# A change to a kernel

A Trainium2 kernel in Tile for eight cores. Each change is traced through the code before it is run; then its result is given, and at the end why.

## The inputs

From the reference program:

~~~python
D_MODEL = 1024
BATCH = 1
SEQ = 512
DEPTH = 1
ATTN_HEADS = 8
HEAD_DIM = 64
ATTN_WIDTH = ATTN_HEADS * HEAD_DIM
CONV_WIDTH = D_MODEL - ATTN_WIDTH
CONV_KERNEL = 31
D_FF = 2816
FFN_KERNEL = 3
BLOCK_Q = 128
IN_WIDTH = 3 * ATTN_WIDTH + 2 * CONV_WIDTH
EPS = 1e-6
MIX_WIDTH = D_MODEL
HG_HEADS = 4
HG_DK = 128
HG_DV = 128
HG_KEY_WIDTH = HG_HEADS * HG_DK
HG_VAL_WIDTH = HG_HEADS * HG_DV
HG_CHUNK = 64
ATT_HEADS = 8
ATT_KV_HEADS = 2
ATT_GROUP = ATT_HEADS // ATT_KV_HEADS
ATT_HD = 64
ATT_Q_WIDTH = ATT_HEADS * ATT_HD
ATT_KV_WIDTH = ATT_KV_HEADS * ATT_HD
WINDOW = 128
ATT_BLOCK = 128
HG_COLS = 2 * HG_KEY_WIDTH + 2 * HG_VAL_WIDTH
ATT_COLS = ATT_Q_WIDTH + 2 * ATT_KV_WIDTH
IN_COLS = HG_COLS + ATT_COLS
CONV_W = 3
_drawn_inputs = setup_float32
def setup_float32(seed=0):
    out = dict(first_inputs(seed))
    for name, value in second_inputs(seed + 1).items():
        if name != "x":
            out[name + "_2"] = value
    return out
def setup_float32(seed=0):
    import zlib
    import numpy as np
    out = dict(_drawn_inputs(seed))
    spreads = {}
    factors = {'norm1_g': 3.983,
     'q_norm_g': 8.0,
     'k_norm_g': 8.0,
     'conv_dw_b': 4.268,
     'conv_ln_g': 5.813,
     'conv_ln_b': 8.0,
     'norm2_g': 4.181,
     'ffn_dw_b': 8.0,
     'norm_mix_w_2': 3.323,
     'b_attn_2': 47.008,
     'hg_norm_w_2': 18.988,
     'sinks_2': 64.0,
     'norm_ffn_w_2': 12.406,
     'conv_b_2': 17.893,
     'final_norm_w_2': 22.957}
    for name, (base, spread) in spreads.items():
        noise = np.random.default_rng([zlib.crc32(name.encode()), seed]).standard_normal(out[name].shape)
        drawn = base * np.exp(spread * noise) if base else spread * noise
        out[name] = __import__('jax').numpy.asarray(drawn.astype(out[name].dtype))
    for name, factor in factors.items():
        out[name] = (out[name] * factor).astype(out[name].dtype)
    return out
def setup_inputs():
    return {k: jnp.asarray(v).astype(jnp.bfloat16) for k, v in setup_float32(0).items()}
~~~

## The kernel

This version passes the check below. Parts that the changes do not touch are left out, as marked.

~~~python
from contextlib import ExitStack
import concourse.bass as bass
from concourse import mybir
BF = mybir.dt.bfloat16
F32 = mybir.dt.float32
HF = mybir.dt.float16
ALU = mybir.AluOpType
ACTF = mybir.ActivationFunctionType
AX = mybir.AxisListType
ENG = mybir.EngineType
GROUPS = [list(range(8))]
EPS = 1e-6
NEG = -1.0e9
ALL8 = ("core_a", "core_b", "hbm")
TW = (128, 128, 96)
LO = slice(0, 64)
HI = slice(64, 128)
def input_shard_spec():
    return {
        "conv_dw_w": (None, None, ALL8),
        "conv_dw_b": (None, ALL8),
        "conv_ln_g": (None, ALL8),
# ... lines 23 to 33 left out
def _dump(name, ap):
    pass
def kernel(tc, ins, outs):
    with tc.manual_schedule(engines={ENG.Activation, ENG.PE, ENG.DVE}):
        _body(tc, ins, outs)
def _body(tc, ins, outs):
# ... lines 40 to 42 left out
    vec = nc.vector
    pool = nc.gpsimd
    mm = nc.tensor.matmul
    def exchange(*pairs, **kw):
        with tc.collective(replica_groups=GROUPS, shared_outs=[d for d, _ in pairs], sems=len(pairs)) as cc:
            incs = [cc.remote_dma_broadcast_einops(d, s, remote_sem=m, **kw) for (d, s), m in zip(pairs, cc.sems)]
            for (d, _), m, inc in zip(pairs, cc.sems, incs):
                cc.wait_inc(m, inc, acquire=[d])
    def all_gather(*pairs):
        exchange(*pairs, repeat="R p f -> S p R f")
    def all_to_all(dst, src):
        exchange((dst, src), rearrange="R p S f -> S p R f")
    def after(dma, ins):
        tc.add_manual_dep(dma.ins, ins.ins.name,
                          mybir.DependencyInfo(mybir.DependencyClass.Sync, mybir.DependencyReason.DATA), reason="weights behind the exchange")
# ... lines 58 to 64 left out
    ):
        def bank(name):
            return pm.tile([128, 512], F32, name=name, tag="mm")
        def small(name):
            return pq.tile([128, 512], F32, name=name, tag="sm")
        def tbank(name, dt):
            return ptp.tile([128, 1024], dt, name=name, tag="tp")
        ph1 = ExitStack()
        w1 = ph1.enter_context(tc.sbuf_pool(name="w1", bufs=1))
        x_sb = w1.tile([128, 4, 1024], BF, name="x_sb")
# ... lines 75 to 77 left out
        pid = nc.sync.partition_id()
# ... lines 79 to 82 left out
        vta = cst.tile([128, 128], BF, name="vta")
        vec.memset(vta[:], 0.0)
        vtb = cst.tile([128, 128], BF, name="vtb")
# ... lines 86 to 95 left out
        win = wts.tile([128, 8, 320], BF, name="win")
# ... lines 97 to 100 left out
        sp = nc.sync.dma_start
        half = bass.ds(cg * 512, 512)
        vtc = cst.tile([3, 128], BF, name="vtc")
# ... lines 104 to 106 left out
        xo = wk.tile([128, 512], BF, name="xo")
        sp(out=xo[:], in_=ins["x"][0][bass.ds(rg * 128, 128), half])
        for i, nm in enumerate(("norm2_g", "norm_mix_w_2", "norm_ffn_w_2")):
            sp(out=vtb[4 * i:4 * i + 4, :], in_=rows(ins[nm][0][half]))
        sp(out=vtb[12:16, :], in_=rows(ins["final_norm_w_2"][half]))
# ... lines 112 to 116 left out
        sp(out=vtb[72:74, :], in_=ins["lb_logits_2"][:, :])
        sp(out=vtb[74:75, 64:128], in_=ins["hg_norm_w_2"][:, :])
        sp(out=vtb[75:76, 0:64], in_=ins["b_attn_2"][:, bass.ds(pid * 64, 64)])
        sp(out=vtb[75:76, 64:128], in_=ins["b_attn_2"][:, bass.ds(kv * 64 + 512, 64)])
        bv = cst.tile([1, 64], BF, name="bv")
        sp(out=bv[:], in_=ins["b_attn_2"][:, bass.ds(kv * 64 + 640, 64)])
        sink_b = cst.tile([128, 1], BF, name="sink_b")
        sp(out=sink_b[:], in_=ins["sinks_2"][0:1, 0:1].broadcast_to([128, 1]))
        wout = wts.tile([128, 8, 512], BF, name="wout", tag="wout")
        sp(out=wout[LO, :, :], in_=ins["w_out"][0][0:512, half].rearrange("(r p) c -> p r c", p=64))
        sp(out=wout[HI, :, :], in_=ins["w_out"][0][512:1024, half].rearrange("(r p) c -> p r c", p=64))
        wup = wts.tile([128, 8, 704], BF, name="wup", tag="wup")
        for i in range(2):
            sp(out=wup[:, :, i * 352:(i + 1) * 352],
               in_=ins["w_up"][0, :, bass.ds(pid * 352 + i * 2816, 352)].rearrange("(k p) c -> p k c", p=128))
        def load_down(t, src, j, gate):
            w = TW[j]
            d = sp(out=t[0:w, :, j, :], in_=src[:, half].rearrange("(r q) c -> q r c", q=352)[j * 128:j * 128 + w, :, :])
            if gate is not None:
                after(d, gate)
        wdown = wts.tile([128, 8, 3, 512], BF, name="wdown", tag="wdown")
        identf = cst.tile([128, 128], F32, name="identf")
# ... lines 139 to 141 left out
        mhalf = cst.tile([128, 4], F32, name="mhalf")
        pool.memset(mhalf[:], -0.5)
        wz = cst.tile([128, 512], BF, name="wz")
        vec.memset(wz[:], 0.0)
        onesf = cst.tile([128, 128], F32, name="onesf")
        vec.memset(onesf[:], 1.0)
        ones = cst.tile([128, 128], BF, name="ones")
        vec.memset(ones[:], 1.0)
        bd = cst.tile([128, 128], BF, name="bd")
# ... lines 151 to 153 left out
        hind = cst.tile([128, 2], F32, name="hind")
# ... lines 155 to 157 left out
        eps_t = cst.tile([128, 1], F32, name="eps_t")
        vec.memset(eps_t[:], EPS)
        ident = cst.tile([128, 128], BF, name="ident")
        vec.tensor_copy(ident[:], identf[:])
        identh = cst.tile([128, 128], HF, name="identh")
        vec.tensor_copy(identh[:], identf[:])
        idst = cst.tile([128, 64], F32, name="idst")
        vec.tensor_copy(idst[LO, :], identf[LO, 0:64])
        vec.tensor_copy(idst[HI, :], identf[HI, 64:128])
        zer = cst.tile([128, 512], F32, name="zer")
        vec.memset(zer[:], 0.0)
        cpad = w1.tile([128, 544], HF, name="cpad")
        vec.memset(cpad[:], 0.0)
        msk1 = cst.tile([128, 128], BF, name="msk1")
# ... lines 172 to 174 left out
        msk2 = cst.tile([128, 256], BF, name="msk2")
# ... lines 176 to 180 left out
        tri = cst.tile([128, 128], F32, name="tri")
# ... lines 182 to 185 left out
        def warm(n):
            ps = small("warm")
            for _ in range(n):
                mm(ps[:], lhsT=wz[:, 0:128], rhs=wz[:], start=True, stop=True)
        warm(15)
        va = cst.tile([128, 128], F32, name="va")
        tpa = small("tpa")[:].bitcast(BF)
        tpx = {}
        def x_transpose(k):
            tpx[k] = tp = (tbank("tpx", BF)[:] if k % 3 == 0 else bank("tpx")[:].bitcast(BF))
            for t in range(4):
                nc.tensor.transpose(tp[:, t * 128:(t + 1) * 128], x_sb[:, t, k * 128:(k + 1) * 128], ident[:])
# ... lines 198 to 201 left out
        ssq = w1.tile([128, 4], F32, name="ssq")
        junk = w1.tile([128, 1024], BF, name="junk", tag="sg", bufs=2)
        junk2 = w1.tile([128, 1024], BF, name="junk2", tag="sg", bufs=2)
# ... lines 205 to 208 left out
        vec.tensor_copy(va[:], tpa[:, 0:128])
        def rsqrt(o, i, scale):
            act(o, i, ACTF.Ln, scale=scale, bias=eps_t[:])
            act(o, o, ACTF.Exp, scale=-0.5)
        def spread(cols, name, src=None):
            n = cols.shape[1]
            dg = wk.tile([128, n, 128], F32, name=name + "_dg", tag="dg", bufs=2)
            vec.tensor_tensor(dg[:], identf[:].unsqueeze(1).broadcast_to([128, n, 128]),
                              cols.unsqueeze(2).broadcast_to([128, n, 128]), ALU.mult)
            return dg[:].rearrange("p t r -> p (t r)")
        xg = w1.tile([128, 8, 512], HF, name="xg")
        ab_ps = bank("ab_ps")
        rstd1 = w1.tile([128, 4], F32, name="rstd1")
        rbp = small("rbp")
        rb1 = w1.tile([128, 512], F32, name="rb1")
# ... lines 224 to 239 left out
        cdg = w1.tile([128, 16, 64], BF, name="cdg")
        pool.tensor_tensor(cdg[:], idst[:].unsqueeze(1).broadcast_to([128, 16, 64]),
                           va[:, 10:26].unsqueeze(2).broadcast_to([128, 16, 64]), ALU.mult)
        def row_rstd(ss, name):
            r = wk.tile([128, 4], F32, name=name)
            pool.tensor_scalar(r[:], ss, 1.0 / 1024, EPS, ALU.mult, ALU.add)
            pool.tensor_tensor(r[:], r[:], mhalf[:], ALU.pow)
            return r
# ... lines 248 to 250 left out
        ab = w1.tile([128, 512], F32, name="ab")
        vec.tensor_tensor(ab[:], ab_ps[:], rb1[:], ALU.mult)
        def sigmoid_exp(o, i):
            act(o, i, ACTF.Exp, scale=-1.0)
            act(o, o, ACTF.Ln, bias=1.0)
            act(o, o, ACTF.Exp, scale=-1.0)
        sgb = w1.tile([64, 512], F32, name="sgb")
        sigmoid_exp(sgb[:], ab[HI, :])
        qk = w1.tile([128, 512], F32, name="qk")
# ... lines 260 to 267 left out
        qks = w1.tile([128, 512], BF, name="qks")
        act(qks[:], qk[:], ACTF.Square)
        qss = small("qss")
        mm(qss[:], lhsT=bd[:], rhs=qks[:], start=True, stop=True)
        qr = w1.tile([128, 512], F32, name="qr")
# ... lines 273 to 275 left out
        v1 = w1.tile([128, 4, 64], HF, name="v1")
        vec.tensor_tensor(v1[:], v_ps[:, 0:256].rearrange("p (t c) -> p t c", t=4),
                          rstd1[:].unsqueeze(2).broadcast_to([128, 4, 64]), ALU.mult)
        qkn = w1.tile([128, 512], HF, name="qkn")
        vec.scalar_tensor_tensor(qkn[:], qk[:], va[:, 8:9], qr[:], ALU.mult, ALU.mult)
        qT = qkn[LO, :]
        kT = w1.tile([64, 512], HF, name="kT")
        vec.tensor_copy(kT[:], qkn[HI, :])
        vc = cst.tile([128, 3], F32, name="vc")
        tpc = tbank("tpc", BF)
        nc.tensor.transpose(tpc[:, 0:3], vtc[:], ident[0:3, 0:3])
        vec.tensor_copy(vc[:], tpc[:, 0:3])
        cv_ps = bank("cv_ps")
        for i in range(16):
            for h in range(2):
                mm(cv_ps[h * 64:h * 64 + 64, 0:256], lhsT=cdg[:, i, :], rhs=cpad[:, 2 * i + h * 256:2 * i + h * 256 + 256],
                   start=(i == 0), stop=(i == 15))
        cvo = w1.tile([128, 256], F32, name="cvo")
        act(cvo[:], cv_ps[:, 0:256], ACTF.Identity, bias=vc[:, 0:1])
        csq = w1.tile([128, 256], F32, name="csq")
        pool.tensor_tensor(csq[:], cvo[:], cvo[:], ALU.mult)
        zs = {}
        def z_block(i):
            w = 128 * (i + 1)
            z = bank("z")
            mm(z[:, 0:w], lhsT=qT[:, i * 128:(i + 1) * 128], rhs=kT[:, 0:w], start=True, stop=False)
            mm(z[:, w - 128:w], lhsT=ident[:], rhs=msk1[:], start=False, stop=True)
            zs[i] = z
        aws = {}
        def sb_scan(i):
            w = 128 * (i + 1)
            sg = w1.tile([128, 512], F32, name="sg", tag="sg", bufs=2)
            act(sg[:, 0:w], zs[i][:, 0:w], ACTF.Sigmoid, scale=-0.125)
            pr = w1.tile([128, 513], F32, name="pr", tag="pr", bufs=3)
            pool.memset(pr[:, w:w + 1], 1.0)
            vec.tensor_tensor_scan(pr[:, 0:w][:, ::-1], sg[:, 0:w][:, ::-1], zer[:, 0:w], 1.0, ALU.mult, ALU.add)
            prs[i] = pr
        def sb_diff(i, eng):
            w = 128 * (i + 1)
            aws[i] = aw = w1.tile([128, 512], HF, name="aw", tag="aw", bufs=3)
            eng.tensor_tensor(aw[:, 0:w], prs[i][:, 1:w + 1], prs[i][:, 0:w], ALU.subtract)
        prs = {}
        at_ps = bank("at_ps")
        def av_block(i):
            w = 128 * (i + 1)
            tp = tbank("tpw", HF)
            for j in range(i + 1):
                nc.tensor.transpose(tp[:, j * 128:(j + 1) * 128], aws[i][:, j * 128:(j + 1) * 128], identh[:])
            awT = w1.tile([128, 512], HF, name="awT", tag="awT", bufs=2)
            act(awT[:, 0:w], tp[:, 0:w], ACTF.Copy)
            warm(1)
            for j in range(i + 1):
                mm(at_ps[LO, i * 128:(i + 1) * 128], lhsT=v1[:, j, :], rhs=awT[:, j * 128:(j + 1) * 128],
                   start=(j == 0), stop=(j == i))
        z_block(3)
        st_ps = small("st_ps")
        for c in range(2):
            mm(st_ps[:, c:4:2], lhsT=cvo[:, c * 128:(c + 1) * 128], rhs=hind[:], start=True, stop=True)
            mm(st_ps[:, 4 + c:8:2], lhsT=csq[:, c * 128:(c + 1) * 128], rhs=hind[:], start=True, stop=True)
        st = w1.tile([128, 8], F32, name="st")
        vec.tensor_copy(st[:], st_ps[:, 0:8])
        st_all = w1.tile([128, 8, 8], F32, name="st_all")
        all_gather((st_all[:], st[:]))
        sb_scan(3)
        sb_diff(3, pool)
        z_block(2)
        sb_scan(2)
        sb_diff(2, pool)
        z_block(1)
        sb_scan(1)
        z_block(0)
        ms = w1.tile([128, 8], F32, name="ms")
        got_stats = vec.tensor_reduce(ms[:], st_all[:].rearrange("p r c -> p c r"), axis=AX.X, op=ALU.add)
        load_down(wdown, ins["w_down"][0], 0, got_stats)
        load_down(wdown, ins["w_down"][0], 1, got_stats)
        msq = w1.tile([128, 4], F32, name="msq")
        vec.tensor_scalar(ms[:], ms[:], 1.0 / 512, None, ALU.mult)
        vec.tensor_tensor(msq[:], ms[:, 0:4], ms[:, 0:4], ALU.mult)
        vec.tensor_tensor(msq[:], ms[:, 4:8], msq[:], ALU.subtract)
        vec.tensor_scalar(msq[:], msq[:], 0.0, EPS, ALU.max, ALU.add)
        lrs = w1.tile([128, 4], F32, name="lrs")
        pool.tensor_tensor(lrs[:], msq[:], mhalf[:], ALU.pow)
        lgm = spread(ms[:, 0:4], "lgm")
        sb_diff(1, vec)
        av_block(3)
        ln_ps = bank("ln_ps")
        def ln_spread(s, lg):
            for h in range(2):
                mm(ln_ps[h * 64:h * 64 + 64, s * 256:(s + 1) * 256], lhsT=onesf[:, 0:64], rhs=lg[:, h * 256:(h + 1) * 256], start=True, stop=True)
        ln_spread(0, lgm)
        lgr = spread(lrs[:], "lgr")
        sb_scan(0)
        sb_diff(0, vec)
        av_block(2)
        ln_spread(1, lgr)
        av_block(1)
        av_block(0)
        lx = w1.tile([128, 256], F32, name="lx")
        vec.tensor_tensor(lx[:], cvo[:], ln_ps[:, 0:256], ALU.subtract)
        vec.tensor_tensor(lx[:], lx[:], ln_ps[:, 256:512], ALU.mult)
        sgc = w1.tile([128, 256], F32, name="sgc")
        act(sgc[:], lx[:], ACTF.Sigmoid, scale=vc[:, 1:2], bias=vc[:, 2:3])
        vec.tensor_scalar(lx[:], lx[:], vc[:, 1:2], vc[:, 2:3], ALU.mult, ALU.add)
        pay1 = wk.tile([128, 8, 128], HF, name="pay1")
        p1 = pay1[:].rearrange("p (r s) t -> p r s t", s=2)
        a4 = at_ps[LO, :].rearrange("p (r t) -> p r t", r=4)
        act(p1[LO, :, 0, :], a4, ACTF.Copy)
        for h in range(2):
# ... lines 384 to 389 left out
        mx = wk.tile([128, 8, 128], HF, name="mx1")
        all_to_all(mx[:], pay1[:])
        def scaled(xt, gcol, name):
            t = wk.tile([128, 4, 128], F32, name=name, tag="xresg", bufs=2)
            for k in range(4):
                act(t[:, k, :], xt[:, k, :], ACTF.Copy, scale=vb[:, gcol + k:gcol + k + 1])
            return t
        vb = cst.tile([128, 128], F32, name="vb")
# ... lines 398 to 400 left out
        xoT = wk.tile([128, 4, 128], F32, name="xoT", tag="xres", bufs=3)
        tpo = tbank("tpo", BF)
        for k in range(4):
            nc.tensor.transpose(tpo[:, k * 128:(k + 1) * 128], xo[:, k * 128:(k + 1) * 128], ident[:])
        act(xoT[:].rearrange("p k t -> p (k t)"), tpo[:, 0:512], ACTF.Copy)
        xog = scaled(xoT, 0, "xog")
        nc.scalar.preload_act_table_set("silu_and_others")
        warm(6)
        def residual(bk, res, resg, gcol, name, dt, final=False):
            xn = wk.tile([128, 4, 128], F32, name=name, tag="xres", bufs=3)
            sq = wk.tile([128, 4, 128], BF, name=name + "_sq", tag="n_sq")
            ss = small(name + "_ss")
            pays, evs = [], []
            for h in range(2):
                pays.append(wk.tile([128, 128 + h], F32, name=name + "_p%d" % h, tag="n_p%d" % h))
                evs.append(wk.tile([128, 8, 128 + h], F32, name=name + "_e%d" % h, tag="n_e%d" % h, bufs=2))
            p16 = [t[:].bitcast(dt) for t in pays]
            def pay(h):
                for k in range(2):
                    vec.scalar_tensor_tensor(p16[h][:, k * 128:(k + 1) * 128], bk[h][:, k * 128:(k + 1) * 128],
                                             vb[:, gcol + 2 * h + k:gcol + 2 * h + k + 1], resg[:, 2 * h + k, :], ALU.mult, ALU.add)
            def plain(h):
                vec.tensor_tensor(xn[:, 2 * h:2 * h + 2, :], bk[h][:, 0:256].rearrange("p (k t) -> p k t", k=2), res[:, 2 * h:2 * h + 2, :], ALU.add)
                act(sq[:, 2 * h:2 * h + 2, :], xn[:, 2 * h:2 * h + 2, :], ACTF.Square)
                for k in range(2):
                    mm(ss[:, 0:1], lhsT=sq[:, 2 * h + k, :], rhs=ones[:, 0:1], start=(h + k == 0), stop=(h + k == 2))
            warm(2)
            pay(0)
            plain(0)
            plain(1)
            pay(1)
            vec.tensor_copy(pays[1][:, 128:129], ss[:, 0:1])
            all_gather((evs[0][:], pays[0][:]), (evs[1][:], pays[1][:]))
            return xn, [t[:].bitcast(dt) for t in evs], evs[1][:, :, 128]
        def row_sums(sv, name):
            s4 = wk.tile([128, 4], F32, name=name + "_s4")
            vec.tensor_tensor(s4[:], sv[:, 0:8:2], sv[:, 1:8:2], ALU.add)
            return row_rstd(s4[:], name + "_rs")
        def hblk(evs, n):
            h, c, k = n // 4, (n // 2) % 2, n % 2
            return c * 4 + h * 2 + k, evs[h][:, c:8:2, k * 128:(k + 1) * 128]
        marks_op = {}
        def out_proj(w, m, name):
            bk = []
            for h in range(2):
                ps = bank(name + "_ps")
                for d in range(2):
                    for r in range(8):
                        c = (2 * h + d) * 128
                        i = mm(ps[:, d * 128:(d + 1) * 128], lhsT=w[:, r, c:c + 128], rhs=m[:, r, :], start=(r == 0), stop=(r == 7))
                        marks_op.setdefault(name, i)
                bk.append(ps)
            return bk
        def ffn(evs, sums, wu, wd, vbase, name, dt, started=None):
            marks = {}
            def up_part(ps, lo, w, steps):
                for n in steps:
                    b, h = hblk(evs, n)
                    i = mm(ps[0:w].rearrange("p (r t) -> p r t", r=4), lhsT=wu[:, b, lo:lo + w], rhs=h, start=(n == 0), stop=(n == 7))
                    marks.setdefault("up", i)
            def up(lo, w, nm):
                ps = bank(name + nm)
                up_part(ps, lo, w, range(8))
                return ps[0:w]
            gs, as_, s2s, rcs = {}, {}, {}, {}
            tapc = lambda j, t: vb[0:TW[j], vbase + 3 * j + t:vbase + 3 * j + t + 1]
            def gate_a(j, ps):
                w = TW[j]
                gs[j] = g = wk.tile([128, 514], F32, name=name + "_g", tag="ffn_g", bufs=3)
                pool.memset(g[:, 0:2], 0.0)
                vec.tensor_tensor(g[0:w, 2:514], ps, rb[0:w, :], ALU.mult)
                as_[j] = a0 = wk.tile([128, 512], F32, name=name + "_a0", tag="ffn_a", bufs=3)
                act(a0[0:w], g[0:w, 2:514], ACTF.Identity, scale=tapc(j, 2), bias=vb[0:w, vbase + 9 + j:vbase + 10 + j])
            def gate_b(j):
                w = TW[j]
                g, a0 = gs[j], as_[j]
                vec.scalar_tensor_tensor(a0[0:w], g[0:w, 1:513], tapc(j, 1), a0[0:w], ALU.mult, ALU.add)
                vec.scalar_tensor_tensor(a0[0:w], g[0:w, 0:512], tapc(j, 0), a0[0:w], ALU.mult, ALU.add)
                s = wk.tile([128, 512], F32, name=name + "_s", tag="ffn_s", bufs=2)
                act(s[0:w], a0[0:w], ACTF.Silu)
                s2 = wk.tile([128, 512], F32, name=name + "_s2", tag="ffn_s2", bufs=3)
                pool.tensor_tensor(s2[0:w], s[0:w], rb[0:w, :], ALU.mult)
                s2s[j] = s2
            def val(j, ps):
                w = TW[j]
                pay = wk.tile([128, 8, 128], dt, name=name + "_pay%d" % j, tag="f_pay%d" % j)
                pv = pay[0:w].rearrange("p (r s) t -> p r s t", s=2)
                r4 = lambda a: a.rearrange("p (r t) -> p r t", r=4)
                vec.tensor_tensor(pv[:, :, 0, :], r4(ps), r4(s2s[j][0:w]), ALU.mult)
                vec.tensor_copy(pv[:, :, 1, :], pv[:, :, 0, :])
                rc = wk.tile([128, 8, 128], dt, name=name + "_rc%d" % j, tag="f_rc%d" % j)
                all_to_all(rc[0:w], pay[0:w])
                rcs[j] = rc
# ... lines 494 to 499 left out
            rs = row_sums(sums, name)
            rbd = spread(rs[:], name)
            up_part(g0, 0, 128, range(4, 8))
            up_part(g1, 128, 128, range(4, 8))
            rbps = small(name + "_rbp")
            mm(rbps[:], lhsT=onesf[:], rhs=rbd, start=True, stop=True)
            rb = wk.tile([128, 512], F32, name=name + "_rb", tag="rb")
            act(rb[:], rbps[:], ACTF.Copy)
            gate_a(0, g0[:])
            gate_a(1, g1[:])
# ... lines 510 to 514 left out
            gate_b(2)
            val(0, u0)
            u1 = up(480, 128, "_u1")
            val(1, u1)
            u2 = up(608, 96, "_u2")
            val(2, u2)
            bk = [bank(name + "_d%d" % h) for h in range(2)]
            def down(j, h, first, last):
                w = TW[j]
                for r in range(8):
                    for d in range(2):
                        c = (2 * h + d) * 128
                        mm(bk[h][:, d * 128:(d + 1) * 128], lhsT=wd[0:w, r, j, c:c + 128], rhs=rcs[j][0:w, r, :],
                           start=(first and r == 0 and d == 0), stop=(last and r == 7 and d == 1), skip_group_check=True)
# ... lines 529 to 533 left out
        x1, e1, sums1 = residual(bk1, xoT, xog, 0, "x1", HF)
        _dump("x1", x1[:])
        x1g = scaled(x1, 4, "x1g")
        bkf, mk1 = ffn(e1, sums1, wup, wdown, 48, "f1", HF, lambda i: load_down(wdown, ins["w_down"][0], 2, i))
        win2 = wts.tile([128, 8, 640], BF, name="win2")
        w2 = ins["w_in_2"][0]
        for lo, off, n in ((128, rg * 128 + 512, 128), (256, pid * 64 + 2048, 64), (320, kv * 64 + 2560, 64),
                           (448, rg * 128 - cg * 64 + 1088, 64), (512, pid * 64 + 1024, 64),
                           (576, kv * 64 + 2688, 64), (0, rg * 128, 128), (384, pid * 64 + 1536, 64)):
            after(sp(out=win2[:, :, lo:lo + n], in_=w2[:, bass.ds(off, n)].rearrange("(k p) c -> p k c", p=128)), mk1["up"])
        x2, e2, sums2 = residual(bkf, x1, x1g, 4, "x2", HF)
        _dump("x2", x2[:])
        ph2 = ExitStack()
        w2p = ph2.enter_context(tc.sbuf_pool(name="w2p", bufs=1, reuse_waits="tile"))
        def f32t(name, shape=(128, 512)):
            return w2p.tile(list(shape), F32, name=name)
        nc.scalar.preload_act_table_set("natural_log_exp_and_others")
        lbd = f32t("lbd", (128, 1))
        pool.tensor_tensor(lbd[:], vb[:, 72:73], vb[:, 73:74], ALU.subtract)
        lb = f32t("lb", (128, 1))
        sigmoid_exp(lb[:], lbd[:])
        oml = f32t("oml", (128, 1))
        pool.tensor_scalar(oml[:], lb[:], -1.0, 1.0, ALU.mult, ALU.add)
        nml = f32t("nml", (128, 1))
        pool.tensor_scalar(nml[:], oml[:], -1.0, None, ALU.mult)
        sink = f32t("sink", (128, 1))
        pool.tensor_copy(sink[:], sink_b[:])
        qb8 = f32t("qb8", (128, 1))
        pool.tensor_scalar(qb8[:], vb[:, 75:76], 0.125, None, ALU.mult)
        vbl = w2p.tile([128, 4, 2, 128], HF, name="vbl")
# ... lines 564 to 566 left out
        bvp = small("bvp")
        mm(bvp[:, 0:64], lhsT=ones[0:1, :], rhs=bv[:], start=True, stop=True)
        bvb = f32t("bvb", (128, 64))
        act(bvb[:], bvp[:, 0:64], ACTF.Copy)
        warm(2)
        marks = {}
        def proj2(lo, n, ps, steps):
            for s in steps:
                b, h = hblk(e2, s)
                marks[lo] = mm(ps.rearrange("p (r t) -> p r t", r=4), lhsT=win2[:, b, lo:lo + n], rhs=h, start=(s == 0), stop=(s == 7))
# ... lines 577 to 588 left out
        proj2(256, 128, qk2_ps[:], range(4, 8))
        rb2 = f32t("rb2")
        act(rb2[:], rb2ps[:], ACTF.Copy)
        hfs = f32t("hfs")
        vec.tensor_tensor(hfs[:], hf_ps[:], rb2[:], ALU.mult)
        sf = f32t("sf")
        sigmoid_exp(sf[:], hfs[:])
        qks2 = f32t("qks2")
        vec.tensor_tensor(qks2[:], qk2_ps[:], rb2[:], ALU.mult)
        lnf = f32t("lnf")
        act(lnf[:], sf[:], ACTF.Ln, scale=oml[:], bias=lb[:])
        kk = f32t("kk")
        pool.tensor_scalar(kk[:], sf[:], nml[:], oml[:], ALU.mult, ALU.add)
        q2 = w2p.tile([64, 512], HF, name="q2")
        vec.tensor_scalar(q2[:], qks2[LO, :], 0.125, qb8[LO, :], ALU.mult, ALU.add)
        k2 = w2p.tile([64, 512], HF, name="k2")
        vec.tensor_scalar(k2[:], qks2[HI, :], vb[HI, 75:76], None, ALU.add)
        vn = w2p.tile([128, 4, 192], HF, name="vn")
# ... lines 607 to 620 left out
        for t in range(4):
            act(vn[:, t, :], vcol(t), ACTF.Copy, scale=rs2[:, t:t + 1])
        pool.tensor_tensor(vn[:, :, 128:192], vn[:, :, 128:192], bvb[:].unsqueeze(1).broadcast_to([128, 4, 64]), ALU.add)
        for h in range(2):
# ... lines 625 to 628 left out
        sm = f32t("sm", (128, 4))
        es = f32t("es", (128, 4))
        rd = f32t("rd", (128, 4))
        vec.reduce_max(mxs[:, 0:1], zb[0][:, 128:256], axis=AX.X)
        vec.reduce_max(mxs[:, 1:2], zb[0][:, 256:512], axis=AX.X)
        cb = f32t("cb", (128, 8, 64))
        vec.tensor_tensor_scan(cb[:].rearrange("p i l -> p (i l)"), lnf[:], zer[:], 0.0, ALU.add, ALU.add)
        hq_ps = bank("hq_ps")
        proj2(0, 128, hq_ps[:], range(8))
        bc = f32t("bc", (128, 8, 64))
        vec.tensor_tensor(bc[:], cb[:], cb[:, :, 31:32].broadcast_to([128, 8, 64]), ALU.subtract)
        vec.tensor_scalar(bc[:], bc[:], 42.0, -42.0, ALU.min, ALU.max)
        bcf = bc[:].rearrange("p i l -> p (i l)")
# ... lines 642 to 648 left out
        ger = f32t("ger", (128, 64, 8))
# ... lines 650 to 654 left out
        kt = w2p.tile([128, 512], BF, name="kt")
        vec.tensor_tensor(kt[:], kk[:], en[:], ALU.mult)
        tpk = tbank("tpk", BF)
        for t in range(4):
            nc.tensor.transpose(tpk[:, t * 128:(t + 1) * 128], kt[:, t * 128:(t + 1) * 128], ident[:])
        kn = w2p.tile([128, 4, 128], BF, name="kn")
        act(kn[:].rearrange("p t c -> p (t c)"), tpk[:, 0:512], ACTF.Copy)
        qt = w2p.tile([128, 512], BF, name="qt")
        vec.scalar_tensor_tensor(qt[:], hq_ps[:], 128.0 ** -0.5, rbe[:], ALU.mult, ALU.mult)
        hu = [bank("hu0"), bank("hu1")]
        for h in range(2):
# ... lines 666 to 669 left out
        for t in range(4):
            mm(sc_ps[:, t * 128:(t + 1) * 128], lhsT=kt[:, t * 128:(t + 1) * 128], rhs=qt[:, t * 128:(t + 1) * 128], start=True, stop=True)
        gp_ps = bank("gp_ps")
        proj2(384, 64, gp_ps[HI, :], range(8))
        T = w2p.tile([128, 128, 8], BF, name="T")
        for h in range(2):
            vec.tensor_tensor_scan(T[:, h * 64:(h + 1) * 64, :].rearrange("p v i -> p (v i)"), hu[h][:],
                                   ger[:].rearrange("p v i -> p (v i)"), 0.0, ALU.add, ALU.mult)
        gs = f32t("gs")
        vec.tensor_tensor(gs[HI, :], gp_ps[HI, :], rb2[HI, :], ALU.mult)
        p2 = f32t("p2", (128, 4, 256))
        for i in range(4):
            lo = 0 if i else 128
            act(p2[:, i, lo:256], zb[i // 2][:, (i % 2) * 256 + lo:(i % 2) * 256 + 256], ACTF.Exp, bias=nm[:, i:i + 1], accum_out=sm[:, i:i + 1])
        act(es[:], nm[:], ACTF.Exp, bias=sink[:])
        vec.tensor_tensor(rd[:], sm[:], es[:], ALU.add)
        vec.reciprocal(rd[:], rd[:])
        scm = w2p.tile([128, 4, 128], BF, name="scm")
# ... lines 688 to 691 left out
        o_ps = bank("o_ps")
        for t in range(4):
            mm(o_ps[:, t * 128:(t + 1) * 128], lhsT=vn[:, t, 0:128], rhs=scm[:, t, :], start=True, stop=False)
            for i in (2 * t, 2 * t + 1):
                if i:
                    mm(o_ps[:, i * 64:(i + 1) * 64], lhsT=T[:, :, i - 1], rhs=qt[:, i * 64:(i + 1) * 64], start=False, stop=(i == 2 * t + 1))
        osq = w2p.tile([128, 512], BF, name="osq")
        act(osq[:], o_ps[:], ACTF.Square)
        pb = w2p.tile([128, 4, 256], HF, name="pb")
        for i in range(4):
            lo = 0 if i else 128
            vec.tensor_scalar(pb[:, i, lo:256], p2[:, i, lo:256], rd[:, i:i + 1], None, ALU.mult)
        so_ps = small("so_ps")
        mm(so_ps[:], lhsT=ones[:], rhs=osq[:], start=True, stop=True)
        tp2 = tbank("tp2", HF)
        for i in range(4):
            for c in range(0 if i else 128, 256, 128):
                nc.tensor.transpose(tp2[:, i * 256 + c:i * 256 + c + 128], pb[:, i, c:c + 128], identh[:])
        orr = f32t("orr")
        act(orr[HI, :], so_ps[HI, :], ACTF.Ln, scale=1.0 / 128, bias=eps_t[HI, :])
        act(orr[HI, :], orr[HI, :], ACTF.Exp, scale=-0.5)
        pT = w2p.tile([128, 1024], HF, name="pT")
# ... lines 714 to 723 left out
        pay2 = wk.tile([128, 8, 128], BF, name="pay2")
# ... lines 725 to 731 left out
        wout2 = wts.tile([128, 8, 512], BF, name="wout2", tag="wout")
        wo2 = ins["w_out_2"][0]
        first = marks[256]
        after(sp(out=wout2[HI, :, :], in_=wo2[0:512, half].rearrange("(r p) c -> p r c", p=64)), first)
        after(sp(out=wout2[LO, :, :], in_=wo2[512:1024, half].rearrange("(r p) c -> p r c", p=64)), first)
        wup2 = wts.tile([128, 8, 704], BF, name="wup2", tag="wup")
        for i, nm_ in enumerate(("w_gate_2", "w_up_2")):
            after(sp(out=wup2[:, :, i * 352:(i + 1) * 352], in_=ins[nm_][0].rearrange("(k p) c -> p k c", p=128)), first)
        wdown2 = wts.tile([128, 8, 3, 512], BF, name="wdown2", tag="wdown")
        for j in range(3):
            load_down(wdown2, ins["w_down_2"][0], j, first)
        m2 = wk.tile([128, 8, 128], BF, name="m2")
# ... lines 744 to 752 left out
        x4 = wk.tile([128, 4, 128], F32, name="x4", tag="xres", bufs=3)
        sq4 = wk.tile([128, 4, 128], BF, name="sq4", tag="n_sq")
        y4 = wk.tile([128, 4, 128], BF, name="y4")
        ss4 = small("ss4")
        nc.scalar.preload_act_table_set("natural_log_exp_and_others")
        yrs = [wk.tile([128, 256], BF, name="yr%d" % h) for h in range(2)]
        yes = [wk.tile([128, 8, 256], BF, name="ye%d" % h, tag="n_e%d" % h, bufs=2) for h in range(2)]
        ysum = wk.tile([128, 1], F32, name="ysum")
        ysums = wk.tile([128, 8, 1], F32, name="ysums")
        tpys = [tbank("tpy", BF) for h in range(2)]
        def y_part(h):
            for k in (2 * h, 2 * h + 1):
                vec.scalar_tensor_tensor(y4[:, k, :], bk4[h][:, (k % 2) * 128:(k % 2) * 128 + 128], vb[:, 12 + k:13 + k], x3g[:, k, :], ALU.mult, ALU.add)
        def y_send(h):
            for k in range(2):
                nc.tensor.transpose(tpys[h][:, k * 128:(k + 1) * 128], y4[:, 2 * h + k, :], ident[:])
            if h:
                act(yrs[h][:], tpys[h][:, 0:256], ACTF.Copy)
            else:
                vec.tensor_copy(yrs[h][:], tpys[h][:, 0:256])
        def x4_part(h):
            s = slice(2 * h, 2 * h + 2)
            vec.tensor_tensor(x4[:, s, :], bk4[h][:, 0:256].rearrange("p (k t) -> p k t", k=2), x3[:, s, :], ALU.add)
            act(sq4[:, s, :], x4[:, s, :], ACTF.Square)
            for k in (2 * h, 2 * h + 1):
                mm(ss4[:, 0:1], lhsT=sq4[:, k, :], rhs=ones[:, 0:1], start=(k == 0), stop=(k == 3))
        y_part(0)
        x4_part(0)
        y_send(0)
        x4_part(1)
        y_part(1)
        vec.tensor_copy(ysum[:], ss4[:, 0:1])
        y_send(1)
        _dump("x4", x4[:])
        all_gather((yes[0][:], yrs[0][:]), (ysums[:], ysum[:]), (yes[1][:], yrs[1][:]))
        rsf = wk.tile([128, 4], F32, name="rsf")
# ... lines 789 to 791 left out
        for h in range(2):
            yo = wk.tile([128, 8, 256], BF, name="yo%d" % h, tag="f_yo%d" % h)
# ... lines 794 to 802 left out
~~~

## The check

Each version is built for the chip and then run in the instruction-level simulator with its race detector on. The run must end, and the outputs must be finite and agree with the reference within bounds. A version can fail by a data race, a semaphore race, a deadlock, NaN or inf, wrong values, a read of memory that it has not written, or a refusal by the build. The simulator fills memory that was never written with NaN and refuses most reads of bytes that still belong to an earlier tile. Tile gives a tile its slot at its first write; tiles of one tag take their slots in the order in which the code first writes them, while other ready work may be reordered; a deadlock over slots is found when the kernel is built. The race detector takes semaphore waits and drains, with what follows from them, as order. Queue order serves between TensorE's matmuls and transposes, except in the row-tile case below; on another engine it does not order a compute instruction's write after an earlier compute instruction's read, whatever the distance. It also counts as data races, when nothing orders them, two engines on one PSUM bank and 32-partition quadrant, reads included; two matmuls from different row tiles of one tiling mode into one bank and quadrant; and two Pool instructions in which different Q7 cores both read or both write the same 16 partitions, the cores being counted from each operand's start partition. A wait on an engine's compute instruction covers its earlier compute instructions. Most reads of SBUF or PSUM bytes last written under another tensor's name are refused, padding included.

## Change 1, to the kernel above

~~~diff
--- before.py
+++ after.py
@@ -126,9 +126,10 @@
         sp(out=wout[LO, :, :], in_=ins["w_out"][0][0:512, half].rearrange("(r p) c -> p r c", p=64))
         sp(out=wout[HI, :, :], in_=ins["w_out"][0][512:1024, half].rearrange("(r p) c -> p r c", p=64))
         wup = wts.tile([128, 8, 704], BF, name="wup", tag="wup")
-        for i in range(2):
-            sp(out=wup[:, :, i * 352:(i + 1) * 352],
-               in_=ins["w_up"][0, :, bass.ds(pid * 352 + i * 2816, 352)].rearrange("(k p) c -> p k c", p=128))
+        def load_up(gate):
+            for i in range(2):
+                after(sp(out=wup[:, :, i * 352:(i + 1) * 352],
+                         in_=ins["w_up"][0, :, bass.ds(pid * 352 + i * 2816, 352)].rearrange("(k p) c -> p k c", p=128)), gate)
         def load_down(t, src, j, gate):
             w = TW[j]
             d = sp(out=t[0:w, :, j, :], in_=src[:, half].rearrange("(r q) c -> q r c", q=352)[j * 128:j * 128 + w, :, :])
@@ -265,6 +266,10 @@
             for k in range(8):
                 mm(v_ps[:, t * 64:(t + 1) * 64], lhsT=xg[:, k, t * 128:(t + 1) * 128],
                    rhs=win[:, k, 256:320], start=(k == 0), stop=(k == 7))
+        vc = cst.tile([128, 3], F32, name="vc")
+        tpc = tbank("tpc", BF)
+        nc.tensor.transpose(tpc[:, 0:3], vtc[:], ident[0:3, 0:3])
+        vec.tensor_copy(vc[:], tpc[:, 0:3])
         qks = w1.tile([128, 512], BF, name="qks")
         act(qks[:], qk[:], ACTF.Square)
         qss = small("qss")
@@ -281,19 +286,15 @@
         qT = qkn[LO, :]
         kT = w1.tile([64, 512], HF, name="kT")
         vec.tensor_copy(kT[:], qkn[HI, :])
-        vc = cst.tile([128, 3], F32, name="vc")
-        tpc = tbank("tpc", BF)
-        nc.tensor.transpose(tpc[:, 0:3], vtc[:], ident[0:3, 0:3])
-        vec.tensor_copy(vc[:], tpc[:, 0:3])
         cv_ps = bank("cv_ps")
         for i in range(16):
             for h in range(2):
                 mm(cv_ps[h * 64:h * 64 + 64, 0:256], lhsT=cdg[:, i, :], rhs=cpad[:, 2 * i + h * 256:2 * i + h * 256 + 256],
                    start=(i == 0), stop=(i == 15))
         cvo = w1.tile([128, 256], F32, name="cvo")
-        act(cvo[:], cv_ps[:, 0:256], ACTF.Identity, bias=vc[:, 0:1])
+        vec.tensor_scalar(cvo[:], cv_ps[:, 0:256], vc[:, 0:1], None, ALU.add)
         csq = w1.tile([128, 256], F32, name="csq")
-        pool.tensor_tensor(csq[:], cvo[:], cvo[:], ALU.mult)
+        vec.tensor_tensor(csq[:], cvo[:], cvo[:], ALU.mult)
         zs = {}
         def z_block(i):
             w = 128 * (i + 1)
@@ -327,41 +328,42 @@
             for j in range(i + 1):
                 mm(at_ps[LO, i * 128:(i + 1) * 128], lhsT=v1[:, j, :], rhs=awT[:, j * 128:(j + 1) * 128],
                    start=(j == 0), stop=(j == i))
-        z_block(3)
         st_ps = small("st_ps")
         for c in range(2):
             mm(st_ps[:, c:4:2], lhsT=cvo[:, c * 128:(c + 1) * 128], rhs=hind[:], start=True, stop=True)
             mm(st_ps[:, 4 + c:8:2], lhsT=csq[:, c * 128:(c + 1) * 128], rhs=hind[:], start=True, stop=True)
+        z_block(3)
+        z_block(2)
         st = w1.tile([128, 8], F32, name="st")
         vec.tensor_copy(st[:], st_ps[:, 0:8])
         st_all = w1.tile([128, 8, 8], F32, name="st_all")
         all_gather((st_all[:], st[:]))
         sb_scan(3)
         sb_diff(3, pool)
-        z_block(2)
         sb_scan(2)
         sb_diff(2, pool)
         z_block(1)
-        sb_scan(1)
         z_block(0)
         ms = w1.tile([128, 8], F32, name="ms")
         got_stats = vec.tensor_reduce(ms[:], st_all[:].rearrange("p r c -> p c r"), axis=AX.X, op=ALU.add)
+        load_up(got_stats)
         load_down(wdown, ins["w_down"][0], 0, got_stats)
-        load_down(wdown, ins["w_down"][0], 1, got_stats)
         msq = w1.tile([128, 4], F32, name="msq")
-        vec.tensor_scalar(ms[:], ms[:], 1.0 / 512, None, ALU.mult)
-        vec.tensor_tensor(msq[:], ms[:, 0:4], ms[:, 0:4], ALU.mult)
-        vec.tensor_tensor(msq[:], ms[:, 4:8], msq[:], ALU.subtract)
+        vec.scalar_tensor_tensor(msq[:], ms[:, 0:4], 1.0 / (512 * 512), ms[:, 0:4], ALU.mult, ALU.mult)
+        mean = w1.tile([128, 4], F32, name="mean")
+        vec.tensor_scalar(mean[:], ms[:, 0:4], 1.0 / 512, None, ALU.mult)
+        vec.scalar_tensor_tensor(msq[:], ms[:, 4:8], 1.0 / 512, msq[:], ALU.mult, ALU.subtract)
         vec.tensor_scalar(msq[:], msq[:], 0.0, EPS, ALU.max, ALU.add)
         lrs = w1.tile([128, 4], F32, name="lrs")
         pool.tensor_tensor(lrs[:], msq[:], mhalf[:], ALU.pow)
-        lgm = spread(ms[:, 0:4], "lgm")
+        lgm = spread(mean[:], "lgm")
+        sb_scan(1)
         sb_diff(1, vec)
-        av_block(3)
         ln_ps = bank("ln_ps")
         def ln_spread(s, lg):
             for h in range(2):
                 mm(ln_ps[h * 64:h * 64 + 64, s * 256:(s + 1) * 256], lhsT=onesf[:, 0:64], rhs=lg[:, h * 256:(h + 1) * 256], start=True, stop=True)
+        av_block(3)
         ln_spread(0, lgm)
         lgr = spread(lrs[:], "lgr")
         sb_scan(0)
@@ -369,13 +371,13 @@
         av_block(2)
         ln_spread(1, lgr)
         av_block(1)
-        av_block(0)
         lx = w1.tile([128, 256], F32, name="lx")
         vec.tensor_tensor(lx[:], cvo[:], ln_ps[:, 0:256], ALU.subtract)
         vec.tensor_tensor(lx[:], lx[:], ln_ps[:, 256:512], ALU.mult)
         sgc = w1.tile([128, 256], F32, name="sgc")
         act(sgc[:], lx[:], ACTF.Sigmoid, scale=vc[:, 1:2], bias=vc[:, 2:3])
         vec.tensor_scalar(lx[:], lx[:], vc[:, 1:2], vc[:, 2:3], ALU.mult, ALU.add)
+        av_block(0)
         pay1 = wk.tile([128, 8, 128], HF, name="pay1")
         p1 = pay1[:].rearrange("p (r s) t -> p r s t", s=2)
         a4 = at_ps[LO, :].rearrange("p (r t) -> p r t", r=4)
@@ -404,6 +406,24 @@
             nc.tensor.transpose(tpo[:, k * 128:(k + 1) * 128], xo[:, k * 128:(k + 1) * 128], ident[:])
         act(xoT[:].rearrange("p k t -> p (k t)"), tpo[:, 0:512], ACTF.Copy)
         xog = scaled(xoT, 0, "xog")
+        def f32c(name, shape):
+            return cst.tile(list(shape), F32, name=name)
+        lbd = f32c("lbd", (128, 1))
+        pool.tensor_tensor(lbd[:], vb[:, 72:73], vb[:, 73:74], ALU.subtract)
+        lb = f32c("lb", (128, 1))
+        act(lb[:], lbd[:], ACTF.Sigmoid)
+        oml = f32c("oml", (128, 1))
+        pool.tensor_scalar(oml[:], lb[:], -1.0, 1.0, ALU.mult, ALU.add)
+        nml = f32c("nml", (128, 1))
+        pool.tensor_scalar(nml[:], oml[:], -1.0, None, ALU.mult)
+        sink = f32c("sink", (128, 1))
+        pool.tensor_copy(sink[:], sink_b[:])
+        qb8 = f32c("qb8", (128, 1))
+        pool.tensor_scalar(qb8[:], vb[:, 75:76], 0.125, None, ALU.mult)
+        bvp = small("bvp")
+        mm(bvp[:, 0:64], lhsT=ones[0:1, :], rhs=bv[:], start=True, stop=True)
+        bvb = f32c("bvb", (128, 64))
+        act(bvb[:], bvp[:, 0:64], ACTF.Copy)
         nc.scalar.preload_act_table_set("silu_and_others")
         warm(6)
         def residual(bk, res, resg, gcol, name, dt, final=False):
@@ -500,9 +520,9 @@
             rs = row_sums(sums, name)
             rbd = spread(rs[:], name)
             up_part(g0, 0, 128, range(4, 8))
-            up_part(g1, 128, 128, range(4, 8))
             rbps = small(name + "_rbp")
             mm(rbps[:], lhsT=onesf[:], rhs=rbd, start=True, stop=True)
+            up_part(g1, 128, 128, range(4, 8))
             rb = wk.tile([128, 512], F32, name=name + "_rb", tag="rb")
             act(rb[:], rbps[:], ACTF.Copy)
             gate_a(0, g0[:])
@@ -512,8 +532,8 @@
             gate_b(0)
             gate_a(2, g2)
             gate_b(1)
+            val(0, u0)
             gate_b(2)
-            val(0, u0)
             u1 = up(480, 128, "_u1")
             val(1, u1)
             u2 = up(608, 96, "_u2")
@@ -534,7 +554,7 @@
         x1, e1, sums1 = residual(bk1, xoT, xog, 0, "x1", HF)
         _dump("x1", x1[:])
         x1g = scaled(x1, 4, "x1g")
-        bkf, mk1 = ffn(e1, sums1, wup, wdown, 48, "f1", HF, lambda i: load_down(wdown, ins["w_down"][0], 2, i))
+        bkf, mk1 = ffn(e1, sums1, wup, wdown, 48, "f1", HF, lambda i: [load_down(wdown, ins["w_down"][0], j, i) for j in (1, 2)])
         win2 = wts.tile([128, 8, 640], BF, name="win2")
         w2 = ins["w_in_2"][0]
         for lo, off, n in ((128, rg * 128 + 512, 128), (256, pid * 64 + 2048, 64), (320, kv * 64 + 2560, 64),
@@ -545,29 +565,13 @@
         _dump("x2", x2[:])
         ph2 = ExitStack()
         w2p = ph2.enter_context(tc.sbuf_pool(name="w2p", bufs=1, reuse_waits="tile"))
-        def f32t(name, shape=(128, 512)):
-            return w2p.tile(list(shape), F32, name=name)
+        def f32t(name, shape=(128, 512), tag=None):
+            return w2p.tile(list(shape), F32, name=name, tag=tag or name)
         nc.scalar.preload_act_table_set("natural_log_exp_and_others")
-        lbd = f32t("lbd", (128, 1))
-        pool.tensor_tensor(lbd[:], vb[:, 72:73], vb[:, 73:74], ALU.subtract)
-        lb = f32t("lb", (128, 1))
-        sigmoid_exp(lb[:], lbd[:])
-        oml = f32t("oml", (128, 1))
-        pool.tensor_scalar(oml[:], lb[:], -1.0, 1.0, ALU.mult, ALU.add)
-        nml = f32t("nml", (128, 1))
-        pool.tensor_scalar(nml[:], oml[:], -1.0, None, ALU.mult)
-        sink = f32t("sink", (128, 1))
-        pool.tensor_copy(sink[:], sink_b[:])
-        qb8 = f32t("qb8", (128, 1))
-        pool.tensor_scalar(qb8[:], vb[:, 75:76], 0.125, None, ALU.mult)
         vbl = w2p.tile([128, 4, 2, 128], HF, name="vbl")
         pool.memset(vbl[:], 0.0)
         ge = f32t("ge", (128, 8))
         pool.memset(ge[:], 0.0)
-        bvp = small("bvp")
-        mm(bvp[:, 0:64], lhsT=ones[0:1, :], rhs=bv[:], start=True, stop=True)
-        bvb = f32t("bvb", (128, 64))
-        act(bvb[:], bvp[:, 0:64], ACTF.Copy)
         warm(2)
         marks = {}
         def proj2(lo, n, ps, steps):
@@ -589,11 +593,11 @@
         proj2(256, 128, qk2_ps[:], range(4, 8))
         rb2 = f32t("rb2")
         act(rb2[:], rb2ps[:], ACTF.Copy)
-        hfs = f32t("hfs")
+        hfs = f32t("hfs", tag="hfs")
         vec.tensor_tensor(hfs[:], hf_ps[:], rb2[:], ALU.mult)
         sf = f32t("sf")
         sigmoid_exp(sf[:], hfs[:])
-        qks2 = f32t("qks2")
+        qks2 = f32t("qks2", tag="qks2")
         vec.tensor_tensor(qks2[:], qk2_ps[:], rb2[:], ALU.mult)
         lnf = f32t("lnf")
         act(lnf[:], sf[:], ACTF.Ln, scale=oml[:], bias=lb[:])
@@ -620,7 +624,6 @@
                    rhs=win2[:, c * 4 + h * 2 + k, 448:640], start=(s == 0), stop=(s == 7))
         for t in range(4):
             act(vn[:, t, :], vcol(t), ACTF.Copy, scale=rs2[:, t:t + 1])
-        pool.tensor_tensor(vn[:, :, 128:192], vn[:, :, 128:192], bvb[:].unsqueeze(1).broadcast_to([128, 4, 64]), ALU.add)
         for h in range(2):
             p = slice(h * 64, h * 64 + 64)
             pool.tensor_copy(vbl[p, :, h, :], vn[p, :, 0:128])
@@ -633,8 +636,13 @@
         vec.reduce_max(mxs[:, 1:2], zb[0][:, 256:512], axis=AX.X)
         cb = f32t("cb", (128, 8, 64))
         vec.tensor_tensor_scan(cb[:].rearrange("p i l -> p (i l)"), lnf[:], zer[:], 0.0, ALU.add, ALU.add)
+        gp_ps = bank("gp_ps")
+        for n in range(4):
+            for h in range(2):
+                b, a = hblk(e2, 4 * h + n)
+                mm(gp_ps[h * 64:h * 64 + 64, :].rearrange("p (r t) -> p r t", r=4), lhsT=win2[:, b, 384:448], rhs=a, start=(n == 0), stop=(n == 3))
         hq_ps = bank("hq_ps")
-        proj2(0, 128, hq_ps[:], range(8))
+        proj2(0, 128, hq_ps[:], range(4))
         bc = f32t("bc", (128, 8, 64))
         vec.tensor_tensor(bc[:], cb[:], cb[:, :, 31:32].broadcast_to([128, 8, 64]), ALU.subtract)
         vec.tensor_scalar(bc[:], bc[:], 42.0, -42.0, ALU.min, ALU.max)
@@ -657,10 +665,17 @@
         tpk = tbank("tpk", BF)
         for t in range(4):
             nc.tensor.transpose(tpk[:, t * 128:(t + 1) * 128], kt[:, t * 128:(t + 1) * 128], ident[:])
+        proj2(0, 128, hq_ps[:], range(4, 8))
         kn = w2p.tile([128, 4, 128], BF, name="kn")
         act(kn[:].rearrange("p t c -> p (t c)"), tpk[:, 0:512], ACTF.Copy)
+        gs2 = f32t("gs2", tag="hfs")
+        act(gs2[HI, :], gp_ps[LO, :], ACTF.Copy)
+        gs = f32t("gs")
+        vec.tensor_tensor(gs[HI, :], gp_ps[HI, :], gs2[HI, :], ALU.add)
         qt = w2p.tile([128, 512], BF, name="qt")
         vec.scalar_tensor_tensor(qt[:], hq_ps[:], 128.0 ** -0.5, rbe[:], ALU.mult, ALU.mult)
+        pool.tensor_tensor(gs[HI, :], gs[HI, :], rb2[HI, :], ALU.mult)
+        pool.tensor_tensor(vn[:, :, 128:192], vn[:, :, 128:192], bvb[:].unsqueeze(1).broadcast_to([128, 4, 64]), ALU.add)
         hu = [bank("hu0"), bank("hu1")]
         for h in range(2):
             hv = hu[h][:].rearrange("p (v i) -> p i v", i=8)
@@ -669,21 +684,18 @@
         sc_ps = bank("sc_ps")
         for t in range(4):
             mm(sc_ps[:, t * 128:(t + 1) * 128], lhsT=kt[:, t * 128:(t + 1) * 128], rhs=qt[:, t * 128:(t + 1) * 128], start=True, stop=True)
-        gp_ps = bank("gp_ps")
-        proj2(384, 64, gp_ps[HI, :], range(8))
         T = w2p.tile([128, 128, 8], BF, name="T")
-        for h in range(2):
-            vec.tensor_tensor_scan(T[:, h * 64:(h + 1) * 64, :].rearrange("p v i -> p (v i)"), hu[h][:],
-                                   ger[:].rearrange("p v i -> p (v i)"), 0.0, ALU.add, ALU.mult)
-        gs = f32t("gs")
-        vec.tensor_tensor(gs[HI, :], gp_ps[HI, :], rb2[HI, :], ALU.mult)
         p2 = f32t("p2", (128, 4, 256))
         for i in range(4):
             lo = 0 if i else 128
             act(p2[:, i, lo:256], zb[i // 2][:, (i % 2) * 256 + lo:(i % 2) * 256 + 256], ACTF.Exp, bias=nm[:, i:i + 1], accum_out=sm[:, i:i + 1])
         act(es[:], nm[:], ACTF.Exp, bias=sink[:])
-        vec.tensor_tensor(rd[:], sm[:], es[:], ALU.add)
-        vec.reciprocal(rd[:], rd[:])
+        for h in range(2):
+            vec.tensor_tensor_scan(T[:, h * 64:(h + 1) * 64, :].rearrange("p v i -> p (v i)"), hu[h][:],
+                                   ger[:].rearrange("p v i -> p (v i)"), 0.0, ALU.add, ALU.mult)
+            if h == 0:
+                vec.tensor_tensor(rd[:], sm[:], es[:], ALU.add)
+                vec.reciprocal(rd[:], rd[:])
         scm = w2p.tile([128, 4, 128], BF, name="scm")
         vec.tensor_tensor(scm[:], sc_ps[:].rearrange("p (t c) -> p t c", t=4), tri[:].unsqueeze(1).broadcast_to([128, 4, 128]), ALU.mult)
         sgl = f32t("sgl")
@@ -695,19 +707,19 @@
             for i in (2 * t, 2 * t + 1):
                 if i:
                     mm(o_ps[:, i * 64:(i + 1) * 64], lhsT=T[:, :, i - 1], rhs=qt[:, i * 64:(i + 1) * 64], start=False, stop=(i == 2 * t + 1))
-        osq = w2p.tile([128, 512], BF, name="osq")
-        act(osq[:], o_ps[:], ACTF.Square)
         pb = w2p.tile([128, 4, 256], HF, name="pb")
         for i in range(4):
             lo = 0 if i else 128
-            vec.tensor_scalar(pb[:, i, lo:256], p2[:, i, lo:256], rd[:, i:i + 1], None, ALU.mult)
+            act(pb[:, i, lo:256], p2[:, i, lo:256], ACTF.Copy, scale=rd[:, i:i + 1])
+        osq = w2p.tile([128, 512], BF, name="osq")
+        act(osq[:], o_ps[:], ACTF.Square)
         so_ps = small("so_ps")
         mm(so_ps[:], lhsT=ones[:], rhs=osq[:], start=True, stop=True)
         tp2 = tbank("tp2", HF)
         for i in range(4):
             for c in range(0 if i else 128, 256, 128):
                 nc.tensor.transpose(tp2[:, i * 256 + c:i * 256 + c + 128], pb[:, i, c:c + 128], identh[:])
-        orr = f32t("orr")
+        orr = f32t("orr", tag="qks2")
         act(orr[HI, :], so_ps[HI, :], ACTF.Ln, scale=1.0 / 128, bias=eps_t[HI, :])
         act(orr[HI, :], orr[HI, :], ACTF.Exp, scale=-0.5)
         pT = w2p.tile([128, 1024], HF, name="pT")
@@ -763,13 +775,9 @@
         def y_part(h):
             for k in (2 * h, 2 * h + 1):
                 vec.scalar_tensor_tensor(y4[:, k, :], bk4[h][:, (k % 2) * 128:(k % 2) * 128 + 128], vb[:, 12 + k:13 + k], x3g[:, k, :], ALU.mult, ALU.add)
-        def y_send(h):
+        def y_turn(h):
             for k in range(2):
                 nc.tensor.transpose(tpys[h][:, k * 128:(k + 1) * 128], y4[:, 2 * h + k, :], ident[:])
-            if h:
-                act(yrs[h][:], tpys[h][:, 0:256], ACTF.Copy)
-            else:
-                vec.tensor_copy(yrs[h][:], tpys[h][:, 0:256])
         def x4_part(h):
             s = slice(2 * h, 2 * h + 2)
             vec.tensor_tensor(x4[:, s, :], bk4[h][:, 0:256].rearrange("p (k t) -> p k t", k=2), x3[:, s, :], ALU.add)
@@ -777,12 +785,14 @@
             for k in (2 * h, 2 * h + 1):
                 mm(ss4[:, 0:1], lhsT=sq4[:, k, :], rhs=ones[:, 0:1], start=(k == 0), stop=(k == 3))
         y_part(0)
+        y_turn(0)
         x4_part(0)
-        y_send(0)
         x4_part(1)
+        vec.tensor_copy(yrs[0][:], tpys[0][:, 0:256])
         y_part(1)
         vec.tensor_copy(ysum[:], ss4[:, 0:1])
-        y_send(1)
+        y_turn(1)
+        act(yrs[1][:], tpys[1][:, 0:256], ACTF.Copy)
         _dump("x4", x4[:])
         all_gather((yes[0][:], yrs[0][:]), (ysums[:], ysum[:]), (yes[1][:], yrs[1][:]))
         rsf = wk.tile([128, 4], F32, name="rsf")
~~~

### Trace

1. The hunks in order.
- `load_up(gate)`: the wup DMAs (tag wup) now go behind `got_stats`.
- `vc`/`tpc` moved before `qss` (tag tp).
- `cvo` and `csq` moved to VectorE.
- `st_ps` before `z_block(3)`; z2 pulled up; `sb_scan(1)` delayed (tags mm, sm, sg, pr).
- Statistics rewritten with a new tile `mean`.
- `av_block(0)` after the lx/sgc chain.
- lbd, lb, oml, nml, sink, qb8, bvb moved to cst; `bvp` moved (tag sm).
- ffn: `rbps` before the end of g1; `val(0)` before `gate_b(2)`; wdown part 1 now loaded in the `started` lambda.
- f32t takes a tag; gs2 uses tag hfs, orr uses tag qks2.
- The vn bias add moves from before the `vbl` copies to after `qt`.
- gp_ps is split over partition halves; hq_ps is split in time.
- The gs multiply moves to Pool; rd sits between the T scans; pb moves to ScalarE.
- The tail's y_send is split.

2. Weights. `load_up(got_stats)` is called after wup exists and before ffn. The two writes cover columns 0:352 and 352:704, all of 704. The wdown parts are now 0 at got_stats and 1, 2 inside the `started` lambda. The call to `started` is in left-out ffn lines; it previously loaded part 2, and all matmuls that read part 1 come later in `down`. `mm(... rhs=h)` that marks "up" does not read wdown, so no cycle forms.

3. vc and cvo. `nc.tensor.transpose(tpc[:, 0:3], vtc[:], ident[0:3, 0:3])` needs vtc and ident, both written near the top. `vec.tensor_scalar(cvo[:], cv_ps[:, 0:256], vc[:, 0:1], None, ALU.add)` has one PSUM tensor input and an fp32 SBUF pointer scalar. The value is the same as Identity with bias. csq squares SBUF fp32. Legal and equal.

4. Statistics. msq = (sum/512²)·sum = mean². Then `ms[:, 4:8]*(1/512) - msq` is the variance, still clamped at 0. lgm takes `mean`, which is written just before. Correct.

5. Slots in the scans. Could the delayed `sb_scan(1)` close a cycle? First writes in mm run cv, z3, z2, z1, z0, at, ln. z3 and z2 are released by the first two Sigmoids, which need nothing later. ScalarE then reads z1 before its av(3) copy. sg (two slots): scan 1 needs scan 3's VectorE scan. pr (three slots): pr0 needs pr3, freed by `sb_diff(3, pool)`. aw (three): aw0 needs av(3)'s transposes, which precede it on PE and do not need aw0. VectorE waits at `ms` for the exchange, whose source `st` was copied before. Each wait points backwards.

6. `av_block(0)` late: lx needs `ln_spread(1, lgr)`, issued on PE before av(1). sgc needs lx. av(0)'s awT copy then follows sgc on ScalarE. aw0 was produced before lx on VectorE. No wait points forward.

7. Constants. vb is filled in left-out lines before `xog`, which already reads it, and lbd follows that. `act(lb[:], lbd[:], ACTF.Sigmoid)` equals the exp/ln chain and stands before the silu preload. bvp is written by the K=1 matmul and read into bvb before `warm(6)` takes the tag. cst grows by a few hundred bytes, and w2p loses a 2 KiB tile; the total cannot be formed.

8. gp_ps. For n=0: h=0 takes hblk(e2,0) into partitions 0-63, h=1 takes hblk(e2,4) into 64-127; n=3 ends with blocks 3 and 7. All eight steps are covered once. Is the second start harmful? The Trainium skill's PSUM page gives the zero region as bank by written quadrants, so the halves are independent. Both have 128 rows, so the row tile is one. `act(gs2[HI, :], gp_ps[LO, :], ACTF.Copy)` then `gs = gp_ps[HI] + gs2[HI]` gives the sum, with one PSUM input. gs2 writes HI in the hfs slot and only HI is read; hfs's last reader was the first Exp of sf.

9. hq_ps: steps 0-3 start, 4-7 stop; transposes in between go to the tp bank. Banks after the move: zb0, zb1, gp, hq, hu0, hu1, sc; gp and hq are released by gs and qt, both before the T scans and needing no hu. The rd between T scans needs sm from ScalarE's p2, which needs only zb and nm. pb follows on ScalarE with rd as scale, a legal pointer. No cycle shows.

10. New Pool neighbours. `pool.tensor_tensor(gs[HI, :], gs[HI, :], rb2[HI, :], ALU.mult)` starts at partition 64 in every operand. Counted from the start partition, cores 0-3 read and write partitions 64-127. The next line, `pool.tensor_tensor(vn[:, :, 128:192], vn[:, :, 128:192], bvb[:]...)`, starts at 0 and covers 128, so cores 4-7 read and write 64-127. That is exactly the pair that the check counts. Is there a wait between them?

11. The gs multiply waits for VectorE's gs add and for rb2. The vn add waits for ScalarE's vn copies, bvb (ScalarE, phase 1), and at most the earlier `vbl` copies that read vn. Neither reads or writes a tile of the other: {gs, rb2} against {vn, bvb}. If Pool's order is swapped, the gs multiply still waits only for gs and rb2; VectorE's gs add depends on gp_ps and gs2, and neither comes from the vn add. The Trainium skill's GPSIMD page says consecutive Pool instructions are no barrier between Q7 cores. Nothing printed orders the pair on either schedule.

12. The removed block also matters. `pool.tensor_copy(vbl[p, :, h, :], vn[p, :, 0:128])` with h=1 starts at 64, cores 0-3 again. Formerly the full-width vn add stood between it and `kk`'s Pool `tensor_scalar` (cores 4-7 on 64-127). If vn's overlap tracking made the copy wait for that add, the wait covered kk as well. Now its data makes the copy wait for the vn ScalarE copies and the vbl memset, which precedes kk. Left-out lines 607-620 may hold other Pool work, so this second pair is only possible.

13. Remaining places. `orr` uses the qks2 slot after q2 and k2 have read it, writing HI and using HI in the printed lines. In ffn, `val(0, u0)` needs s2s[0] from gate_b(0), which comes earlier; g2 and u0 are partly in left-out lines. `rbps` goes to its own sm tile. In the tail, `y_turn(0)` follows `y_part(0)`; yrs[0] is copied before the gather, and yrs[1] after `y_turn(1)`. Both are complete before `all_gather`.

14. Weighing. Values, slots and operand rules hold wherever the lines are printed. The one fault that stands on either Pool order is step 11: gs multiply against vn bias add on partitions 64-127 with different Q7 cores and no wait. Step 12 is a possible second of the same kind. The forecast is a data race reported on Pool. The residual doubt is whether an order arises from left-out lines or from the detector asking for shared bytes.

Verdict before the run: it fails with a data race (chance of passing: 27 in 100).

### Result

The version passed the check.

## Why change 1 passed

A near version was refused by the build:

~~~text
ValueError: Not enough space for pool "w2p" with 54.78125 kb per partition, max_allocated=0 in MemoryType.SB. There was 53.46875 kb per partition left
Pool allocated at kernel.py:661
~~~

From that version to this one:

~~~diff
--- before.py
+++ after.py
@@ -566,6 +566,6 @@
         ph2 = ExitStack()
         w2p = ph2.enter_context(tc.sbuf_pool(name="w2p", bufs=1, reuse_waits="tile"))
-        def f32t(name, shape=(128, 512)):
-            return w2p.tile(list(shape), F32, name=name)
+        def f32t(name, shape=(128, 512), tag=None):
+            return w2p.tile(list(shape), F32, name=name, tag=tag or name)
         nc.scalar.preload_act_table_set("natural_log_exp_and_others")
         vbl = w2p.tile([128, 4, 2, 128], HF, name="vbl")
@@ -594,9 +594,9 @@
         rb2 = f32t("rb2")
         act(rb2[:], rb2ps[:], ACTF.Copy)
-        hfs = f32t("hfs")
+        hfs = f32t("hfs", tag="hfs")
         vec.tensor_tensor(hfs[:], hf_ps[:], rb2[:], ALU.mult)
         sf = f32t("sf")
         sigmoid_exp(sf[:], hfs[:])
-        qks2 = f32t("qks2")
+        qks2 = f32t("qks2", tag="qks2")
         vec.tensor_tensor(qks2[:], qk2_ps[:], rb2[:], ALU.mult)
         lnf = f32t("lnf")
@@ -669,5 +669,5 @@
         kn = w2p.tile([128, 4, 128], BF, name="kn")
         act(kn[:].rearrange("p t c -> p (t c)"), tpk[:, 0:512], ACTF.Copy)
-        gs2 = f32t("gs2")
+        gs2 = f32t("gs2", tag="hfs")
         act(gs2[HI, :], gp_ps[LO, :], ACTF.Copy)
         gs = f32t("gs")
@@ -720,5 +720,5 @@
             for c in range(0 if i else 128, 256, 128):
                 nc.tensor.transpose(tp2[:, i * 256 + c:i * 256 + c + 128], pb[:, i, c:c + 128], identh[:])
-        orr = f32t("orr")
+        orr = f32t("orr", tag="qks2")
         act(orr[HI, :], so_ps[HI, :], ACTF.Ln, scale=1.0 / 128, bias=eps_t[HI, :])
         act(orr[HI, :], orr[HI, :], ACTF.Exp, scale=-0.5)
~~~

The place most likely to break is space in `w2p`, and the deciding rule comes from the message: the pool's slots must fit in what is left. The near version asked for 54.78125 KiB of 53.46875, so it was 1.3125 over. A [128, 512] F32 tile takes 2 KiB per partition. `gs2 = f32t("gs2", tag="hfs")` and `orr = f32t("orr", tag="qks2")` drop two such slots, giving 50.78125 and 2.6875 spare. Either alone would give 52.78125 (not run).

The sharing itself is sound. The printed reader of `hfs` is the first Exp inside `sigmoid_exp(sf[:], hfs[:])`, and those of `qks2` are the `q2` and `k2` instructions. Both come before the new tiles' first writes, and Tile makes a reused slot wait for its earlier accessors. `gs2[HI, :]` is written before the add that reads only HI, so no stale byte is read.

The Pool pair, `gs` multiply and `vn` bias add, was not reported. Pool is absent from `manual_schedule`, so the add may be placed early. Likely a wait then covers it before the multiply, but the run does not show which.

On a chip. No chip run of this version is shown, and a pass in the simulator leaves that open.

The trace in hindsight. Steps 11 and 14 went wrong. Step 10 counted the cores correctly. Step 11 then followed data inputs alone ("still waits only for gs and rb2", and behind them gp_ps and gs2), not the waits that earlier instructions on those engines had already made, and step 14 called the fault present "on either Pool order". It assumed that without looking for other waits; the check says, for one, that a wait on an engine's compute instruction covers its earlier compute instructions. `engines={ENG.Activation, ENG.PE, ENG.DVE}` leaves Pool to the scheduler, and the bias add needs only `vn` and `bvb`, ready well before `gs`. VectorE waits for `kk` (Pool) in `kt` before its `gs` add, but that wait covers the bias add only if Pool runs the add ahead of `kk`, and `kk` needs only `sf`, `nml` and `oml`, with `sf` written on ScalarE before the `vn` copies. A wait on a later Pool result, in the left-out lines, could carry the order; the printed lines do not show one. So "on either Pool order" claimed more than they support, although step 14 did leave a doubt about the left-out lines.

Step 12's possible second pair, `kk` against the `vbl` copies, was not reported in the passing version either. Step 7 stopped at "the total cannot be formed", though its net of one 2 KiB slot fewer was right and pointed to a fit. Steps 8 and 13 closed the slot reuse correctly.

To carry over. When a change adds tiles to a nearly full pool, count the slots by tag and check each shared tag's last reader before the new first write. Before calling two Pool instructions unordered, follow waits through other engines under each placement Tile may choose.
